# A change to a kernel

A Trainium2 kernel in Tile for eight cores. Each change is traced through the code before it is run; then its result is given, and at the end why.

## The inputs

From the reference program:

~~~python
D_MODEL = 2048
BATCH = 1
SEQ = 512
DEPTH = 1
GLA_HEADS = 4
GLA_DK = D_MODEL // 2 // GLA_HEADS
GLA_DV = D_MODEL // GLA_HEADS
GLA_GATE_RANK = 16
GLA_GATE_NORM = 16.0
GDN_HEADS = 16
GDN_DK = D_MODEL // GDN_HEADS
GDN_DV = D_MODEL // GDN_HEADS
CONV_K = 4
CHUNK = 64
N_BRANCH = 2
BRANCH_W = D_MODEL
NORM_EPS = 1e-6
LN_EPS = 1e-5
DEEPNORM_ALPHA = (2 * DEPTH) ** 0.25
DEEPNORM_BETA = (8 * DEPTH) ** -0.25
GLA_QK = GLA_HEADS * GLA_DK
GLA_V = GLA_HEADS * GLA_DV
GDN_QK = GDN_HEADS * GDN_DK
GDN_V = GDN_HEADS * GDN_DV
IN_SPLITS = (GLA_QK, GLA_QK, GLA_V, GLA_V, GLA_GATE_RANK,
             GDN_QK, GDN_QK, GDN_V, GDN_V, GDN_HEADS, GDN_HEADS,
             N_BRANCH * D_MODEL)
IN_IS_VALUE = (False, False, True, False, False,
               False, False, True, False, False, False,
               False)
IN_TOTAL = sum(IN_SPLITS)
CONV_CH = 2 * GDN_QK + GDN_V
kernel_name = "gla_gdn_gated_parallel_deepnorm_adaln"
_first_inputs = setup_float32
~~~

The reference program's inputs, by name, type and shape, before any split over the cores:

~~~text
x: bfloat16 [1, 512, 2048]
c: bfloat16 [1, 2048]
w_ada: bfloat16 [1, 2048, 6144]
b_ada: bfloat16 [1, 6144]
w_in: bfloat16 [1, 2048, 18480]
w_gk2: bfloat16 [1, 16, 1024]
b_gk2: bfloat16 [1, 1024]
conv_w: bfloat16 [1, 4, 6144]
a_log: bfloat16 [1, 16]
dt_bias: bfloat16 [1, 16]
gla_norm_w: bfloat16 [1, 512]
gdn_norm_w: bfloat16 [1, 128]
w_branch: bfloat16 [1, 2, 2048, 2048]
w_out: bfloat16 [1, 2048, 2048]
ln_g: bfloat16 [1, 2048]
ln_b: bfloat16 [1, 2048]
~~~

## The kernel

This version passes the check below.

~~~python
import math
import numpy as np
import ml_dtypes
import concourse.bass as bass
import concourse.tile as tile
from concourse import mybir
from concourse.kernels.custom_comms.mesh import tile_mesh_einops_device
BF = mybir.dt.bfloat16
F32 = mybir.dt.float32
U16 = mybir.dt.uint16
AF = mybir.ActivationFunctionType
ALU = mybir.AluOpType
GROUPS = [list(range(8))]
ALL8 = ("core_a", "core_b", "hbm")
HEAD4 = ("core_a", "core_b")
def input_shard_spec():
    return {
        "w_gk2": (None, None, HEAD4),
        "b_gk2": (None, HEAD4),
        "gla_norm_w": (None, "hbm"),
        "a_log": (None, ALL8),
        "dt_bias": (None, ALL8),
        "w_branch": (None, None, None, ALL8),
        "w_out": (None, None, ALL8),
    }
def _consts():
    s = np.arange(128)[:, None]
    t = np.arange(128)[None, :]
    cols = [np.eye(128)]
    for l in range(7):
        b = 1 << l
        cols.append(-1.0 * ((s // (2 * b) == t // (2 * b)) & (s % (2 * b) < b) & (t % (2 * b) >= b)))
    cols.append(1.0 * (t >= s))
    cols.append(1.0 * ((s < 64) & (t >= 64)))
    cols.append(1.0 * ((s // 64 == t // 64) & (s % 64 < 32) & (t % 64 >= 32)))
    cols.append(1.0 * ((s // 32 == t // 32) & (t >= s)))
    cb = np.concatenate(cols, axis=1).astype(ml_dtypes.bfloat16)
    cf = np.zeros((128, 128 + 2 + 256), np.float32)
    cf[:, 0:128] = np.eye(128)
    cf[64, 128] = 1.0
    cf[65, 129] = 1.0
    cf[64, 130:258] = 1.0
    cf[65, 258:386] = 1.0
    return cb, cf
class Ordered:
    def __init__(self, tc, eng):
        self._tc, self._eng, self.on, self._last = tc, eng, False, None
    def __getattr__(self, name):
        f = getattr(self._eng, name)
        if not self.on or not callable(f):
            return f
        def call(*args, **kw):
            one = f(*args, **kw)
            ins = getattr(one, "ins", None)
            if ins is not None:
                if self._last is not None:
                    self._tc.add_manual_dep(
                        ins, self._last,
                        mybir.DependencyInfo(mybir.DependencyClass.NoSync, mybir.DependencyReason.DATA),
                        reason="issue order",
                    )
                self._last = ins.name
            return one
        return call
    def last(self):
        return self._last
    def order(self, on):
        self.on, self._last = on, None
def issue_after(tc, one, prev):
    tc.add_manual_dep(
        one.ins, prev,
        mybir.DependencyInfo(mybir.DependencyClass.NoSync, mybir.DependencyReason.DATA),
        reason="issue order",
    )
def kernel(tc, ins, outs):
    nc = tc.nc
    out = outs[0]
    V, S, T, G, SP = Ordered(tc, nc.vector), Ordered(tc, nc.scalar), nc.tensor, nc.gpsimd, nc.sync
    pid = SP.partition_id()
    pida = S.partition_id()
    pidg = G.partition_id()
    from contextlib import ExitStack
    es = ExitStack()
    P1 = es.enter_context(tc.sbuf_pool(name="p1", bufs=1))
    PW = es.enter_context(tc.sbuf_pool(name="pw", bufs=2))
    PP = es.enter_context(tc.psum_pool(name="pp", bufs=2))
    PG = es.enter_context(tc.psum_pool(name="pg", bufs=4))
    PL = es.enter_context(tc.psum_pool(name="pl", bufs=2))
    DR = es.enter_context(tc.tile_pool(name="dr", bufs=1, space=bass.MemoryType.DRAM))
    def pproj():
        return PP.tile([128, 512], F32, tag="proj", name="proj")
    def pgd(dt=F32, shape=None):
        return PG.tile(shape or [128, 512], dt, tag="g", name="gk")
    def pla(dt=F32, shape=None):
        return PL.tile(shape or [128, 512], dt, tag="l", name="lk")
    def bt(name, tag="bft", bufs=5, shape=None):
        return PW.tile(shape or [128, 512], BF, tag=tag, bufs=bufs, name=name)
    def ft(name, tag="f32t", bufs=3, shape=None):
        return PW.tile(shape or [128, 512], F32, tag=tag, bufs=bufs, name=name)
    x = ins["x"]
    w_in = ins["w_in"]
    w_ada = ins["w_ada"]
    S.preload_act_table_set("natural_log_exp_and_others")
    cbn, cfn = _consts()
    cbd = nc.inline_tensor(cbn, name="cb_tab")
    seln = np.repeat((np.arange(8)[:, None] // 2 == np.arange(4)[None, :]) * 1.0, 128, axis=1).astype(ml_dtypes.bfloat16)
    seld = nc.inline_tensor(seln, name="sel_tab")
    cfd = nc.inline_tensor(cfn, name="cf_tab")
    cb = P1.tile([128, cbn.shape[1]], BF, name="cb")
    cf = P1.tile([128, cfn.shape[1]], F32, name="cf")
    c16 = P1.tile([16, 128], BF, name="c16")
    SP.dma_start(out=c16[:], in_=ins["c"][0, :].rearrange("(j p) -> j p", p=128))
    ident = cb[:, 0:128]
    def cblk(i):
        return cb[:, i * 128:(i + 1) * 128]
    identf = cf[:, 0:128]
    I2 = cf[64:66, 128:130]
    S.dma_start(out=cb[:, 0:128], in_=cbd[:, 0:128])
    brow = P1.tile([32, 128], BF, name="brow")
    S.dma_start(out=brow[:], in_=ins["b_ada"][0, 0:4096].rearrange("(j p) -> j p", p=128))
    wada = P1.tile([128, 2, 16, 256], BF, name="wada", tag="big_c")
    for sec in (1, 0):
        SP.dma_start(
            out=wada[:, sec],
            in_=w_ada[0, :, bass.ds(pid * 256 + sec * 2048, 256)].rearrange("(j p) c -> p j c", p=128),
        )
    xs = P1.tile([128, 4, 2048], BF, name="xs", tag="big_a")
    for i, n in ((0, 2), (2, 1), (3, 1)):
        SP.dma_start(out=xs[:, i:i + n], in_=x[0, i * 128:(i + n) * 128, :].rearrange("(a p) c -> p a c", p=128))
    rows = P1.tile([32, 128], BF, name="rows")
    G.memset(rows[:], 0.0)
    G.dma_start(out=rows[29:31], in_=ins["b_ada"][0, bass.ds(pidg * 256 + 4096, 256)].rearrange("(j p) -> j p", p=128))
    for si in range(3):
        G.dma_start(
            out=rows[si * 8:si * 8 + 8],
            in_=ins["conv_w"][0, :, bass.ds(pidg * 256 + si * 2048, 256)].rearrange("t (h c) -> t h c", h=2),
        )
    G.dma_start(out=rows[24:26], in_=ins["b_gk2"][0, :].rearrange("(h c) -> h c", h=2))
    G.dma_start(out=rows[26:28], in_=ins["gla_norm_w"][0, :].rearrange("(h c) -> h c", h=2))
    G.dma_start(out=rows[28:29], in_=ins["gdn_norm_w"][0:1, :])
    ones = P1.tile([128, 128], BF, name="ones")
    V.memset(ones[:], 1.0)
    def const_col(val, name):
        t = P1.tile([128, 1], F32, name=name)
        V.memset(t[:], val)
        return t
    eps6 = const_col(1e-6, "eps6")
    eps5 = const_col(1e-5, "eps5")
    ln16 = const_col(-math.log(16.0), "ln16")
    lnqk = const_col(-0.5 * math.log(128.0), "lnqk")
    zc = const_col(0.0, "zc")
    def sigm(e, src_ap):
        S.activation(e, src_ap, AF.Exp, scale=-1.0)
        V.tensor_scalar(e, e, 1e18, None, ALU.min)
    def silu_of(dst, src_ap, e, sb):
        sigm(e, src_ap)
        S.activation(sb, e, AF.Ln, bias=1.0)
        S.activation(sb, sb, AF.Exp, scale=-1.0)
        V.tensor_tensor(dst, src_ap, sb, ALU.mult)
    cs16 = P1.tile([16, 128], BF, name="cs16")
    ce = P1.tile([16, 128], F32, name="ce")
    silu_of(cs16[:], c16[:], ce[:], ce[:])
    pcs = pla(BF, [128, 16])
    T.transpose(pcs[:], cs16[:], ident[0:16, 0:16])
    cs = P1.tile([128, 16], BF, name="cs")
    V.tensor_copy(cs[:], pcs[:])
    pbr = pla(BF, [128, 32])
    T.transpose(pbr[:], brow[:], ident[0:32, 0:32])
    bcol = P1.tile([128, 8, 2, 2], F32, name="bcol")
    V.tensor_copy(bcol[:, :, 0], pbr[:, 0:16].rearrange("p (r i) -> p r i", i=2))
    V.tensor_scalar(bcol[:, :, 1], pbr[:, 16:32].rearrange("p (r i) -> p r i", i=2), 1.0, None, ALU.add)
    def ada_cols(wt_, secs, off, name):
        n = 2 * len(secs)
        pa = pla(F32, [128, n])
        for k, (sec, i) in enumerate([(s_, i_) for s_ in secs for i_ in range(2)]):
            for j in range(16):
                T.matmul(pa[:, k:k + 1], lhsT=wt_[:, sec, j, i * 128:(i + 1) * 128], rhs=cs[:, j:j + 1],
                         start=(j == 0), stop=(j == 15))
        asb = P1.tile([128, n], F32, name=name)
        if off is None:
            V.tensor_copy(asb[:], pa[:])
        else:
            V.tensor_tensor(asb[:], pa[:], pv[:, off:off + n], ALU.add)
        return asb
    asb = ada_cols(wada, [0, 1], None, "asb")
    ada = P1.tile([128, 8, 4], F32, name="ada")
    tile_mesh_einops_device(tc, ada[:], asb[:], repeat="R p c -> S p R c", replica_groups=GROUPS, stream="ada")
    SEC = dict(lq=0, lk=1024, lv=2048, lg=4096, lr=6144, dq=6160, dk=8208, dv=10256, dz=12304,
               db=14352, da=14368, ma=14384, mb=16432)
    RING = 5
    ring_count = [0]
    def ring(name, shape):
        t = P1.tile(shape, BF, name=name, tag="wr", bufs=RING)
        if ring_count[0] < RING:
            G.tensor_copy(t[0:1].rearrange("p a b -> p (a b)")[:, 0:1] if len(shape) == 3
                          else t[0:1].rearrange("p a b c -> p (a b c)")[:, 0:1], asb[0:1, 0:1])
        ring_count[0] += 1
        return t
    wt = {}
    def load_w(key, width, pieces=1):
        t = ring("w_" + key, [128, 16, width])
        n = 16 // pieces
        for k in range(pieces):
            SP.dma_start(
                out=t[:, k * n:(k + 1) * n],
                in_=w_in[0, k * n * 128:(k + 1) * n * 128, bass.ds(pid * width + SEC[key], width)].rearrange(
                    "(j p) c -> p j c", p=128),
            )
        wt[key] = t
    wl = ring("w_l", [128, 16, 256])
    for k in range(2):
        SP.dma_start(
            out=wl[:, 8 * k:8 * k + 8],
            in_=w_in[0, k * 1024:(k + 1) * 1024, bass.ds((pid % 2) * 1024 + (pid // 2) * 256, 256)].rearrange(
                "(j p) c -> p j c", p=128),
        )
    wsm = P1.tile([128, 16, 20], BF, name="wsm")
    G.tensor_copy(wsm[0:1, 0, 0:1], asb[0:1, 0:1])
    SP.dma_start(out=wsm[:, :, 0:16], in_=w_in[0, :, 6144:6160].rearrange("(j p) c -> p j c", p=128))
    SP.dma_start(out=wsm[:, :, 16:18],
                 in_=w_in[0, :, bass.ds(pid * 2 + 14352, 2)].rearrange("(j p) c -> p j c", p=128))
    SP.dma_start(out=wsm[:, :, 18:20],
                 in_=w_in[0, :, bass.ds(pid * 2 + 14368, 2)].rearrange("(j p) c -> p j c", p=128))
    load_w("dk", 256)
    load_w("dq", 256)
    SP.dma_start(out=cf[:], in_=cfd[:, :])
    sel8 = P1.tile([8, 128], BF, name="sel8")
    SP.dma_start(out=sel8[:], in_=seld[:, bass.ds((pid // 2) * 128, 128)])
    wg2 = P1.tile([16, 256], BF, name="wg2")
    SP.dma_start(out=wg2[:], in_=ins["w_gk2"][0])
    ald = P1.tile([128, 2, 2], BF, name="ald")
    SP.dma_start(out=ald[:, 0], in_=ins["a_log"][0:1, :].broadcast_to([128, 2]))
    SP.dma_start(out=ald[:, 1], in_=ins["dt_bias"][0:1, :].broadcast_to([128, 2]))
    load_w("dv", 256)
    SP.dma_start(out=cb[:, 128:], in_=cbd[:, 128:])
    for key in ("lv", "dz", "lg", "mb", "ma"):
        load_w(key, 256)
    wadg = ring("wadg", [128, 1, 16, 256])
    SP.dma_start(
        out=wadg[:, 0],
        in_=w_ada[0, :, bass.ds(pid * 256 + 4096, 256)].rearrange("(j p) c -> p j c", p=128),
    )
    wbr = {}
    for b in (1, 0):
        wbr[b] = ring(f"wbr{b}", [128, 16, 256])
        SP.dma_start(out=wbr[b][:], in_=ins["w_branch"][0, b].rearrange("(j p) c -> p j c", p=128))
    wo = ring("wo", [128, 16, 256])
    SP.dma_start(out=wo[:], in_=ins["w_out"][0].rearrange("(j p) c -> p j c", p=128))
    xr = P1.tile([128, 4, 256], BF, name="xr")
    SP.dma_start(out=xr[:], in_=x[0, :, bass.ds(pid * 256, 256)].rearrange("(j p) c -> p j c", p=128))
    lng = P1.tile([128, 256], BF, name="lng")
    lnb = P1.tile([128, 256], BF, name="lnb")
    for t_, nm in ((lng, "ln_g"), (lnb, "ln_b")):
        SP.dma_start(out=t_[:], in_=ins[nm][0:1, bass.ds(pid * 256, 256)].broadcast_to([128, 256]))
    xT = P1.tile([128, 16, 512], BF, name="xT", tag="xT")
    n = 0
    for i in range(4):
        for j4 in range(4):
            px = pgd(BF)
            for k in range(4):
                j = j4 * 4 + k
                T.transpose(px[:, k * 128:(k + 1) * 128], xs[:, i, j * 128:(j + 1) * 128], ident)
            dst = xT[:, j4 * 4:j4 * 4 + 4, i * 128:(i + 1) * 128]
            src = px[:].rearrange("p (k t) -> p k t", t=128)
            if n % 2 == 0:
                V.tensor_copy(dst, src)
            else:
                S.copy(dst, src)
            n += 1
    adb = P1.tile([128, 8, 2, 2], F32, name="adb")
    V.tensor_tensor(adb[:], ada[:].rearrange("p r (s i) -> p r s i", s=2), bcol[:], ALU.add)
    hT = xT
    for j in range(16):
        r, i = j // 2, j % 2
        if j % 4 != 3:
            V.tensor_scalar(hT[:, j], xT[:, j], adb[:, r, 1, i:i + 1], adb[:, r, 0, i:i + 1], ALU.mult, ALU.add)
        else:
            S.activation(hT[:, j], xT[:, j], AF.Identity, bias=adb[:, r, 0, i:i + 1], scale=adb[:, r, 1, i:i + 1])
    last_mm = [None]
    def projT(w, lo):
        ps = pproj()
        for j in range(16):
            last_mm[0] = T.matmul(ps[:], lhsT=w[:, j, lo:lo + 128], rhs=hT[:, j], start=(j == 0), stop=(j == 15))
        return ps
    qks = P1.tile([128, 2, 512], BF, name="qks", tag="ygdn")
    for hf in range(2):
        ps = projT(wl, hf * 128)
        S.copy(qks[:, hf], ps[:])
    qkd = DR.tile([8, 128, 1024], BF, name="qkd")
    tile_mesh_einops_device(tc, qkd[:], qks[:].rearrange("p a t -> p (a t)"), repeat="R p c -> S R p c",
                            replica_groups=GROUPS, stream="qk")
    qk = P1.tile([128, 2, 2, 512], BF, name="qk", tag="qk")
    for a_ in range(2):
        G.dma_start(out=qk[:, a_].rearrange("p h t -> p (h t)"),
                    in_=qkd[bass.ds((pidg // 2) * 2 + a_, 1), :, :].rearrange("o p c -> p (o c)"))
    prw = pla(BF, [128, 32])
    issue_after(tc, T.transpose(prw[:], rows[:], ident[0:32, 0:32]), last_mm[0].ins.name)
    pv = P1.tile([128, 32], F32, name="pv")
    V.tensor_copy(pv[:], prw[:])
    taps = pv[:, 0:24].rearrange("p (s t h) -> p s t h", s=3, t=4)
    act = {}
    items = [(1, "dk", 0), (1, "dk", 1), (0, "dq", 0), (0, "dq", 1), (2, "dv", 0), (2, "dv", 1)]
    cv = {}
    def conv_step(n):
        if n < 6:
            si, key, h = items[n]
            ps = projT(wt[key], h * 128)
            acc = ft("cacc", "f32t", 3)
            S.mul(acc[:], ps[:], taps[:, si, 3, h:h + 1])
        if 0 <= n - 1 < 6:
            S.activation(cv[n - 1]["sb"][:], cv[n - 1]["sb"][:], AF.Exp, scale=-1.0)
        if 0 <= n - 2 < 4:
            c = cv[n - 2]
            r = ft("rn", "f32t", 3)
            S.activation(r[:], c["pss"][:], AF.Ln, bias=eps6[:])
            rb = bt("rnb")
            S.activation(rb[:], r[:], AF.Exp, scale=-0.5, bias=(lnqk[:] if items[n - 2][1] == "dq" else zc[:]))
        if n < 6:
            accb = bt("accb", "accb", 2)
            for k in range(1, 4):
                dst = acc if k < 3 else accb
                V.scalar_tensor_tensor(dst[:, k:512], ps[:, 0:512 - k], taps[:, si, 3 - k, h:h + 1], acc[:, k:512],
                                       ALU.mult, ALU.add)
            G.tensor_copy(accb[:, 0:3], acc[:, 0:3])
            sb = bt("sgb")
            S.activation(sb[:], accb[:], AF.Exp, scale=-1.0)
        if 0 <= n - 1 < 6:
            c = cv[n - 1]
            _, key1, h1 = items[n - 1]
            y = (P1.tile([128, 512], BF, name=f"y{key1}{h1}", tag=f"yn{key1}{h1}") if key1 == "dv" else bt("y"))
            V.tensor_tensor(y[:], c["acc"][:], c["sb"][:], ALU.mult)
            c["y"] = y
        if n < 6:
            V.tensor_scalar(sb[:], sb[:], 1e18, None, ALU.min)
            S.activation(sb[:], sb[:], AF.Ln, bias=1.0)
            cv[n] = dict(acc=accb, sb=sb)
        if 0 <= n - 1 < 6:
            if key1 == "dv":
                act[key1, h1] = y
            else:
                sq = bt("sq")
                V.tensor_tensor(sq[:], y[:], y[:], ALU.mult)
                c["pss"] = pgd()
                T.matmul(c["pss"][:], lhsT=ones[:], rhs=sq[:], start=True, stop=True)
        if 0 <= n - 2 < 4:
            _, key2, h2 = items[n - 2]
            yn = P1.tile([128, 512], BF, name=f"yn{key2}{h2}", tag=f"yn{key2}{h2}")
            V.tensor_tensor(yn[:], cv[n - 2]["y"][:], rb[:], ALU.mult)
            act[key2, h2] = yn
    psm = pla(F32, [128, 4, 20])
    for c in range(4):
        for j in range(16):
            T.matmul(psm[:, c], lhsT=hT[:, j, c * 128:(c + 1) * 128], rhs=wsm[:, j, :], start=(j == 0), stop=(j == 15))
    smc = P1.tile([128, 4, 66], F32, name="smc")
    G.memset(smc[:], 0.0)
    V.tensor_copy(smc[:, :, 0:16], psm[:, :, 0:16])
    be = P1.tile([128, 4, 2], F32, name="be")
    sigm(be[:], psm[:, :, 16:18])
    S.activation(be[:], be[:], AF.Ln, bias=1.0)
    betc = smc[:, :, 32:34]
    S.activation(betc, be[:], AF.Exp, scale=-1.0)
    aldf = P1.tile([128, 2, 2], F32, name="aldf")
    V.tensor_copy(aldf[:], ald[:])
    nea = P1.tile([128, 2], F32, name="nea")
    S.activation(nea[:], aldf[:, 0], AF.Exp)
    az = P1.tile([128, 4, 2], F32, name="az")
    a1 = P1.tile([128, 4, 2], F32, name="a1")
    V.tensor_tensor(az[:], psm[:, :, 18:20], aldf[:, 1].unsqueeze(1).broadcast_to([128, 4, 2]), ALU.add)
    S.activation(a1[:], az[:], AF.Abs)
    S.activation(a1[:], a1[:], AF.Exp, scale=-1.0)
    S.activation(a1[:], a1[:], AF.Ln, bias=1.0)
    V.scalar_tensor_tensor(az[:], az[:], 0.0, a1[:], ALU.max, ALU.add)
    V.scalar_tensor_tensor(smc[:, :, 64:66], az[:], -1.0, nea[:].unsqueeze(1).broadcast_to([128, 4, 2]), ALU.mult, ALU.mult)
    prt = pla(F32, [66, 512])
    for c in range(4):
        T.transpose(prt[:, c * 128:(c + 1) * 128], smc[:, c], identf)
    lrT = P1.tile([16, 512], BF, name="lrT")
    S.copy(lrT[:], prt[0:16])
    rowt = P1.tile([66, 512], F32, name="rowt")
    cumr = rowt
    rst = P1.tile([128, 512], BF, name="rst")
    G.memset(rst[:], 1.0)
    G.memset(rst[:].rearrange("p (n c) -> p n c", c=128)[:, :, 0:1], 0.0)
    V.tensor_tensor_scan(cumr[64:66], rst[64:66], prt[64:66], 0.0, ALU.mult, ALU.add)
    pcc = pla(F32, [128, 8])
    for c in range(4):
        T.matmul(pcc[:, 2 * c:2 * c + 2], lhsT=cumr[64:66, c * 128:(c + 1) * 128], rhs=I2, start=True, stop=True)
    cols = P1.tile([128, 4, 2], F32, name="cols")
    V.tensor_copy(cols[:], pcc[:].rearrange("p (c h) -> p c h", h=2))
    cumc = cols
    V.order(True)
    S.order(True)
    for n in range(8):
        conv_step(n)
    conv_end = S.last()
    V.order(False)
    S.order(False)
    yg = P1.tile([128, 2, 512], BF, name="ygdn", tag="ygdn")
    gd = {}
    for h in range(2):
        qT, kT, vT = act["dq", h], act["dk", h], act["dv", h]
        pcb = pgd()
        T.matmul(pcb[:], lhsT=cf[64:66, 130 + h * 128:258 + h * 128], rhs=cumr[64:66, :], start=True, stop=True)
        cb3 = pcb[:].rearrange("p (c t) -> p c t", t=128)
        ecb = P1.tile([128, 512], BF, name=f"ecb{h}", tag=f"gs{h}")
        S.activation(ecb[:], pcb[:], AF.Exp)
        lastc = P1.tile([128, 4], F32, name=f"lastc{h}")
        V.tensor_copy(lastc[:], cb3[:, :, 127])
        glast = P1.tile([128, 4], F32, name=f"glast{h}")
        S.activation(glast[:], lastc[:], AF.Exp)
        dec = ft("dec", shape=[128, 4, 128])
        for c in range(4):
            V.tensor_scalar(dec[:, c], cb3[:, c], cumc[:, c, h:h + 1], 0.0, ALU.subtract, ALU.min)
        DT = bt("DT", shape=[128, 4, 128])
        S.activation(DT[:], dec[:], AF.Exp)
        ecol = P1.tile([128, 4], F32, name=f"ecol{h}")
        S.activation(ecol[:], cumc[:, :, h], AF.Exp)
        edec = P1.tile([128, 4], F32, name=f"edec{h}")
        V.tensor_tensor(edec[:], lastc[:], cumc[:, :, h], ALU.subtract)
        S.activation(edec[:], edec[:], AF.Exp)
        pq = pgd()
        pm = pgd()
        for c in range(4):
            sl = slice(c * 128, (c + 1) * 128)
            T.matmul(pq[:, sl], lhsT=kT[:, sl], rhs=qT[:, sl], start=True, stop=True)
            T.matmul(pm[:, sl], lhsT=kT[:, sl], rhs=kT[:, sl], start=True, stop=True)
        DTi = bt("DTi", shape=[128, 4, 128])
        G.tensor_tensor(DTi[:], DT[:], cblk(8).unsqueeze(1).broadcast_to([128, 4, 128]), ALU.mult)
        QKT = P1.tile([128, 4, 128], BF, name=f"QKT{h}")
        V.tensor_tensor(QKT[:], pq[:].rearrange("p (c t) -> p c t", t=128), DTi[:], ALU.mult)
        MT = P1.tile([128, 4, 128], BF, name=f"MT{h}", tag=f"MT{h}")
        for c in range(4):
            V.scalar_tensor_tensor(MT[:, c], pm[:, c * 128:(c + 1) * 128], betc[:, c, h:h + 1], DT[:, c], ALU.mult, ALU.mult)
        ptk = pgd(BF)
        ptv = pgd(BF)
        for c in range(4):
            sl = slice(c * 128, (c + 1) * 128)
            T.transpose(ptk[:, sl], kT[:, sl], ident)
            T.transpose(ptv[:, sl], vT[:, sl], ident)
        kbe = P1.tile([128, 4, 128], BF, name=f"kbe{h}", tag=f"kbe{h}")
        kde = P1.tile([128, 4, 128], BF, name=f"kde{h}")
        vb = P1.tile([128, 4, 128], BF, name=f"vb{h}")
        for c in range(4):
            sl = slice(c * 128, (c + 1) * 128)
            S.mul(kde[:, c], ptk[:, sl], edec[:, c:c + 1])
        V.tensor_tensor(kbe[:], ptk[:].rearrange("p (c t) -> p c t", t=128),
                        ecol[:].unsqueeze(2).broadcast_to([128, 4, 128]), ALU.mult)
        S.copy(vb[:], ptv[:].rearrange("p (c t) -> p c t", t=128))
        qd = P1.tile([128, 512], BF, name=f"qd{h}")
        G.tensor_tensor(qd[:], qT[:], ecb[:], ALU.mult)
        gd[h] = dict(MT=MT, QKT=QKT, kbe=kbe, kde=kde, vb=vb, qd=qd, glast=glast)
    idb = ident.unsqueeze(1).broadcast_to([128, 4, 128])
    XY = {}
    OM = {}
    for l in range(7):
        for h in range(2):
            O = PW.tile([128, 4, 128], BF, tag=f"O{h}", bufs=3, name="O")
            eng = V if l < 3 else G
            eng.tensor_tensor(O[:], gd[h]["MT"][:], cblk(1 + l).unsqueeze(1).broadcast_to([128, 4, 128]), ALU.mult)
            OM[h, l] = O
            if l == 0:
                Y = PW.tile([128, 4, 128], BF, tag=f"Y{h}", bufs=1, name="Y")
                V.tensor_tensor(Y[:], O[:], idb, ALU.add)
                pt = pgd(BF)
                for c in range(4):
                    T.transpose(pt[:, c * 128:(c + 1) * 128], Y[:, c], ident)
                X = PW.tile([128, 4, 128], BF, tag=f"X{h}", bufs=1, name="X")
                S.copy(X[:], pt[:].rearrange("p (c t) -> p c t", t=128))
                XY[h] = (X, Y)
    for l in range(1, 7):
        b = 1 << l
        lo = lambda t: t.rearrange("p (m two b) -> p m two b", two=2, b=b)[:, :, 0, :]
        hi = lambda t: t.rearrange("p (m two b) -> p m two b", two=2, b=b)[:, :, 1, :]
        for h in range(2):
            X, Y = XY[h]
            Xf, Yf = X[:].rearrange("p c t -> p (c t)"), Y[:].rearrange("p c t -> p (c t)")
            O = OM[h, l]
            pp = pgd()
            for c in range(4):
                T.matmul(pp[:, c * 128:(c + 1) * 128], lhsT=O[:, c], rhs=X[:, c], start=True, stop=True)
            Pm = PW.tile([128, 4, 128], BF, tag=f"Pm{h}", bufs=1, name="Pm")
            S.copy(Pm[:], pp[:].rearrange("p (c t) -> p c t", t=128))
            pxy = pgd()
            if l < 6:
                for c in range(4):
                    T.matmul(pxy[:, c * 64:(c + 1) * 64], lhsT=Y[:, c], rhs=lo(Pm[:, c]), start=True, stop=True)
            for c in range(4):
                T.matmul(pxy[:, 256 + c * 64:256 + (c + 1) * 64], lhsT=Pm[:, c], rhs=hi(Y[:, c]), start=True, stop=True)
            if l < 6:
                V.tensor_tensor(lo(Xf), pxy[:, 0:256].rearrange("p (m b) -> p m b", b=b), lo(Xf), ALU.add)
            V.tensor_tensor(hi(Yf), pxy[:, 256:512].rearrange("p (m b) -> p m b", b=b), hi(Yf), ALU.add)
    for h in range(2):
        D = gd[h]
        Y = XY[h][1]
        pwt = pgd()
        for c in range(4):
            T.matmul(pwt[:, c * 128:(c + 1) * 128], lhsT=D["kbe"][:, c], rhs=Y[:, c], start=True, stop=True)
        nwT = P1.tile([128, 4, 128], BF, name=f"nwT{h}", tag=f"MT{h}")
        S.mul(nwT[:], pwt[:].rearrange("p (c t) -> p c t", t=128), -1.0)
        D["nwT"], D["Y"] = nwT, Y
    po = {h: pgd() for h in range(2)}
    st = {}
    for c in range(4):
        for h in range(2):
            D = gd[h]
            sl = slice(c * 128, (c + 1) * 128)
            pr_ = pgd()
            T.matmul(pr_[:, 0:128], lhsT=D["Y"][:, c], rhs=D["vb"][:, c], start=True, stop=(c == 0))
            if c > 0:
                T.matmul(pr_[:, 0:128], lhsT=D["nwT"][:, c], rhs=st[h][:], start=False, stop=True)
            vn = PW.tile([128, 128], BF, tag=f"vn{h}", name="vn")
            V.tensor_scalar(vn[:], pr_[:, 0:128], betc[:, c, h:h + 1], None, ALU.mult)
            if c < 3:
                T.matmul(pr_[:, 128:256], lhsT=D["kde"][:, c], rhs=vn[:], start=True, stop=True)
                sn = PW.tile([128, 128], BF, tag=f"st{h}", name="st")
                if c == 0:
                    V.tensor_copy(sn[:], pr_[:, 128:256])
                else:
                    V.scalar_tensor_tensor(sn[:], st[h][:], D["glast"][:, c:c + 1], pr_[:, 128:256], ALU.mult, ALU.add)
            if c > 0:
                T.matmul(po[h][:, sl], lhsT=st[h][:], rhs=D["qd"][:, sl], start=True, stop=False)
            T.matmul(po[h][:, sl], lhsT=vn[:], rhs=D["QKT"][:, c], start=(c == 0), stop=True)
            if c < 3:
                st[h] = sn
    def inv_rms(pss, scale_ln, bias, r, rb):
        S.activation(r, pss, AF.Ln, bias=eps6[:], scale=scale_ln)
        S.activation(rb, r, AF.Exp, scale=-0.5, bias=bias)
    def gate_silu(ps, name, wcol):
        z = bt("zc", "zz", 2)
        S.copy(z[:], ps[:])
        o = P1.tile([128, 512], BF, name=name, tag=name)
        e = bt("ze", "ze", 2)
        sigm(e[:], z[:])
        S.activation(e[:], e[:], AF.Ln, bias=1.0)
        S.activation(e[:], e[:], AF.Exp, scale=-1.0)
        V.scalar_tensor_tensor(o[:], z[:], wcol, e[:], ALU.mult, ALU.mult)
        return o
    for h in range(2):
        zs = gate_silu(projT(wt["dz"], h * 128), f"zs{h}", pv[:, 28:29])
        sq = bt("sq")
        S.activation(sq[:], po[h][:], AF.Square)
        pss = pgd()
        T.matmul(pss[:], lhsT=ones[:], rhs=sq[:], start=True, stop=True)
        og = bt("og")
        V.tensor_tensor(og[:], po[h][:], zs[:], ALU.mult)
        r = ft("rn")
        rb = bt("rnb")
        inv_rms(pss[:], 1.0 / 128.0, zc[:], r[:], rb[:])
        V.tensor_tensor(yg[:, h], og[:], rb[:], ALU.mult)
    yga = P1.tile([128, 8, 1024], BF, name="yga", tag="big_a")
    tile_mesh_einops_device(tc, yga[:], yg[:].rearrange("p a t -> p (a t)"), repeat="R p c -> S p R c",
                            replica_groups=GROUPS, stream="yg")
    vv = P1.tile([128, 4, 256], BF, name="vv", tag="vv")
    for i in range(4):
        ps = pproj()
        for j in range(16):
            T.matmul(ps[:, 0:256], lhsT=hT[:, j, i * 128:(i + 1) * 128], rhs=wt["lv"][:, j, :], start=(j == 0), stop=(j == 15))
        S.copy(vv[:, i], ps[:, 0:256])
    L = {}
    for hf in range(2):
        pg = pla()
        T.matmul(pg[:], lhsT=wg2[:, hf * 128:(hf + 1) * 128], rhs=lrT[:], start=True, stop=True)
        bcol = pv[:, 24 + hf:25 + hf]
        l1 = ft("l1", "lf", 3)
        issue_after(tc, S.activation(l1[:], pg[:], AF.Abs, bias=bcol), conv_end)
        S.activation(l1[:], l1[:], AF.Exp, scale=-1.0)
        S.activation(l1[:], l1[:], AF.Ln, bias=1.0)
        m = ft("lm", "lf", 3)
        V.tensor_scalar(m[:], pg[:], bcol, 0.0, ALU.add, ALU.min)
        V.tensor_tensor(m[:], m[:], l1[:], ALU.subtract)
        cum = P1.tile([128, 512], F32, name=f"lcum{hf}", tag=f"lcum{hf}")
        V.tensor_tensor_scan(cum[:], rst[:], m[:], 0.0, ALU.mult, ALU.add)
        q, k = qk[:, 0, hf], qk[:, 1, hf]
        def unit(d, scale, src, name):
            e = bt("le", "lb", 4)
            S.activation(e[:], d, AF.Exp, scale=scale)
            o = P1.tile([128, 512], BF, name=f"{name}{hf}")
            (G if name in ("qh", "kd", "km") else V).tensor_tensor(o[:], src, e[:], ALU.mult)
            return o
        R = dict(cum=cum)
        R["qh"] = unit(cum[:], 1.0 / 16.0, q, "qh")
        c3 = cum[:].rearrange("p (n t) -> p n t", t=128)
        d = ft("ld", "lf", 3)
        V.tensor_tensor(d[:].rearrange("p (n t) -> p n t", t=128), c3[:, :, 127:128].broadcast_to([128, 4, 128]), c3, ALU.subtract)
        R["kd"] = unit(d[:], 1.0 / 16.0, k, "kd")
        gl = P1.tile([128, 4], F32, name=f"lgl{hf}")
        S.activation(gl[:], c3[:, :, 127], AF.Exp, scale=1.0 / 16.0)
        R["gl"] = gl
        for b in (64, 32):
            n = 256 // b
            c4 = cum[:].rearrange("p (n t) -> p n t", t=2 * b)
            d = ft("ld", "lf", 3)
            d4 = d[:].rearrange("p (n t) -> p n t", t=2 * b)
            ref = c4[:, :, b - 1:b].broadcast_to([128, n, b])
            V.tensor_tensor(d4[:, :, 0:b], ref, c4[:, :, 0:b], ALU.subtract)
            V.tensor_tensor(d4[:, :, b:2 * b], c4[:, :, b:2 * b], ref, ALU.subtract)
            e = bt("le", "lb", 4)
            S.activation(e[:], d[:], AF.Exp, scale=1.0 / 16.0)
            for nm, src in (("q", q), ("k", k)):
                o = P1.tile([128, 512], BF, name=f"{nm}{b}_{hf}")
                (G if nm == "k" else V).tensor_tensor(o[:], src, e[:], ALU.mult)
                R[f"{nm}{b}"] = o
        c5 = cum[:].rearrange("p (n t) -> p n t", t=32)
        d = ft("ld", "lf", 3)
        V.tensor_tensor(d[:].rearrange("p (n t) -> p n t", t=32), c5, c5[:, :, 15:16].broadcast_to([128, 16, 32]), ALU.subtract)
        R["qm"] = unit(d[:], 1.0 / 16.0, q, "qm")
        R["km"] = unit(d[:], -1.0 / 16.0, k, "km")
        L[hf] = R
    A = P1.tile([128, 4, 128], BF, name="lA", tag="yndq0")
    def attn(qn, kn):
        ps = pla()
        for c in range(4):
            sl = slice(c * 128, (c + 1) * 128)
            for hf in range(2):
                T.matmul(ps[:, sl], lhsT=L[hf][kn][:, sl], rhs=L[hf][qn][:, sl], start=(hf == 0), stop=(hf == 1))
        return ps[:].rearrange("p (c t) -> p c t", t=128)
    def bm(i):
        return cblk(i).unsqueeze(1).broadcast_to([128, 4, 128])
    p64 = attn("q64", "k64")
    V.tensor_tensor(A[:], p64, bm(9), ALU.mult)
    p32 = attn("q32", "k32")
    A2 = P1.tile([128, 4, 128], BF, name="lA2", tag="yndq1")
    V.tensor_tensor(A2[:], p32, bm(10), ALU.mult)
    V.tensor_tensor(A[:], A[:], A2[:], ALU.add)
    pmd = attn("qm", "km")
    for c in range(4):
        V.copy_predicated(A[:, c], cblk(11).bitcast(U16), pmd[:, c])
    kdt = {}
    for hf in range(2):
        pt = pla(BF)
        for c in range(4):
            sl = slice(c * 128, (c + 1) * 128)
            T.transpose(pt[:, sl], L[hf]["kd"][:, sl], ident)
        kdt[hf] = P1.tile([128, 4, 128], BF, name=f"kdt{hf}", tag=f"yndk{hf}")
        S.copy(kdt[hf][:], pt[:].rearrange("p (c t) -> p c t", t=128))
    SS = {}
    for hf in range(2):
        prev = None
        for c in range(3):
            pk = pla()
            T.matmul(pk[:, 0:256], lhsT=kdt[hf][:, c], rhs=vv[:, c], start=True, stop=True)
            s_ = P1.tile([128, 256], BF, name=f"S{hf}_{c}")
            if prev is None:
                V.tensor_copy(s_[:], pk[:, 0:256])
            else:
                V.scalar_tensor_tensor(s_[:], prev[:], L[hf]["gl"][:, c:c + 1], pk[:, 0:256], ALU.mult, ALU.add)
            SS[hf, c + 1] = s_
            prev = s_
    osb = {}
    sqs = {}
    for dv in range(2):
        ol = pla()
        for c in range(4):
            sl = slice(c * 128, (c + 1) * 128)
            if c > 0:
                for hf in range(2):
                    T.matmul(ol[:, sl], lhsT=SS[hf, c][:, dv * 128:(dv + 1) * 128], rhs=L[hf]["qh"][:, sl],
                             start=(hf == 0), stop=False)
            T.matmul(ol[:, sl], lhsT=vv[:, c, dv * 128:(dv + 1) * 128], rhs=A[:, c], start=(c == 0), stop=True)
        sq = bt("sq", "lb", 4)
        S.activation(sq[:], ol[:], AF.Square)
        sqs[dv] = sq
        osb[dv] = P1.tile([128, 512], BF, name=f"osb{dv}", tag=f"yndv{dv}")
        V.tensor_copy(osb[dv][:], ol[:])
    pssl = pla()
    for dv in range(2):
        T.matmul(pssl[0:1], lhsT=ones[:, 0:1], rhs=sqs[dv][:], start=(dv == 0), stop=(dv == 1))
    ssr = P1.tile([1, 512], BF, name="ssr", tag="lcum0")
    V.tensor_scalar(ssr[:], pssl[0:1], 1.0 / 256.0, None, ALU.mult)
    ss8 = P1.tile([8, 512], BF, name="ss8", tag="lrT")
    tile_mesh_einops_device(tc, ss8[:], ssr[:], repeat="R p c -> S (R p) c", replica_groups=GROUPS, stream="ss")
    yl = P1.tile([128, 4, 2, 128], BF, name="ygla", tag="ygla")
    og = {}
    for dv in range(2):
        gs = gate_silu(projT(wt["lg"], dv * 128), f"gs{dv}", pv[:, 26 + dv:27 + dv])
        og[dv] = bt("og", "lb", 4)
        V.tensor_tensor(og[dv][:], osb[dv][:], gs[:], ALU.mult)
    psr = pla()
    T.matmul(psr[:], lhsT=sel8[:], rhs=ss8[:], start=True, stop=True)
    r = ft("rn", "lf", 3)
    rb = bt("rnb", "lb", 4)
    inv_rms(psr[:], 1.0 / 512.0, ln16[:], r[:], rb[:])
    for dv in range(2):
        V.tensor_tensor(yl[:, :, dv], og[dv][:].rearrange("p (j t) -> p j t", t=128),
                        rb[:].rearrange("p (j t) -> p j t", t=128), ALU.mult)
    yla = P1.tile([128, 4, 8, 256], BF, name="yla", tag="big_c")
    with tc.collective(replica_groups=GROUPS, shared_outs=[yla[:]], sems=4, stream="yl") as cc:
        for j in range(4):
            cc.remote_dma_broadcast_einops(yla[:, j], yl[:, j].rearrange("p i t -> p (i t)"), remote_sem=cc.sems[j],
                                           repeat="R p c -> S p R c")
        for j in range(4):
            cc.wait_inc(cc.sems[j], 16, acquire=[yla[:, j]])
    gcol = ada_cols(wadg, [0], 29, "gcol")
    pgb = pla(F32, [128, 256])
    for i in range(2):
        T.matmul(pgb[:, i * 128:(i + 1) * 128], lhsT=gcol[:, i:i + 1].broadcast_to([128, 128]), rhs=identf,
                 start=True, stop=True)
    gateb = P1.tile([128, 256], F32, name="gateb")
    V.tensor_copy(gateb[:], pgb[:])
    mg = {}
    for key in ("mb", "ma"):
        mg[key] = P1.tile([128, 2, 512], BF, name=f"mg{key}", tag={"mb": "rowt", "ma": "vv"}[key])
        for i in range(2):
            ps = projT(wt[key], i * 128)
            e = bt("me", "ze", 2)
            sigm(e[:], ps[:])
            S.activation(e[:], e[:], AF.Ln, bias=1.0)
            S.activation(mg[key][:, i], e[:], AF.Exp, scale=-1.0)
    t1 = P1.tile([128, 2, 512], F32, name="t1", tag="qk")
    for i in range(2):
        ps = pproj()
        for kk in range(16):
            T.matmul(ps[:], lhsT=wbr[1][:, kk, i * 128:(i + 1) * 128],
                     rhs=yga[:, kk // 2, (kk % 2) * 512:(kk % 2 + 1) * 512], start=(kk == 0), stop=(kk == 15))
        V.tensor_tensor(t1[:, i], ps[:], mg["mb"][:, i], ALU.mult)
    lng8 = P1.tile([128, 256], BF, name="lng8")
    V.tensor_scalar(lng8[:], lng[:], 0.125, None, ALU.mult)
    m18 = P1.tile([128, 2], F32, name="m18")
    V.memset(m18[:, 0:1], -1.0)
    V.memset(m18[:, 1:2], 8.0)
    mall = P1.tile([128, 4, 8, 256], BF, name="mall", tag="xT")
    stall = P1.tile([128, 4, 8, 2], F32, name="stall")
    fa = P1.tile([128, 4, 8, 256], BF, name="fa", tag="big_a")
    NQ = 4
    with tc.collective(replica_groups=GROUPS, shared_outs=[mall[:], stall[:], fa[:]], sems=12, stream="tail") as cc:
        sem = cc.sems
        for j in range(NQ):
            ts = slice(j * 128, (j + 1) * 128)
            ps = pproj()
            for i in range(2):
                for kk in range(16):
                    T.matmul(ps[:, i * 128:(i + 1) * 128], lhsT=wbr[0][:, kk, i * 128:(i + 1) * 128],
                             rhs=yla[:, j, kk // 2, (kk % 2) * 128:(kk % 2 + 1) * 128],
                             start=(kk == 0), stop=(kk == 15))
            t0 = PW.tile([128, 2, 128], F32, tag="t0", bufs=1, name="t0")
            V.tensor_tensor(t0[:], ps[:, 0:256].rearrange("p (i t) -> p i t", i=2), mg["ma"][:, :, ts], ALU.mult)
            mq = P1.tile([128, 2, 128], BF, name=f"mq{j}", tag=["qm0", "km0", "q64_1", "k64_1"][j])
            V.tensor_tensor(mq[:], t0[:], t1[:, :, ts], ALU.add)
            cc.remote_dma_broadcast_einops(mall[:, j], mq[:].rearrange("p i t -> p (i t)"), remote_sem=sem[j],
                                           repeat="R p c -> S p R c")
        rr = {}
        def out_cols(j):
            cc.wait_inc(sem[j], 16, acquire=[mall[:, j]])
            ps = pproj()
            for kk in range(16):
                T.matmul(ps[:, 0:256], lhsT=mall[:, j, kk // 2, (kk % 2) * 128:(kk % 2 + 1) * 128], rhs=wo[:, kk],
                         start=(kk == 0), stop=(kk == 15))
            r = P1.tile([128, 256], F32, name=f"r{j}", tag=["q64_0", "k64_0", "q32_0", "k32_0"][j])
            V.tensor_tensor(r[:], ps[:, 0:256], gateb[:], ALU.mult)
            V.scalar_tensor_tensor(r[:], xr[:, j], 2.0 ** 0.25, r[:], ALU.mult, ALU.add)
            bs = PW.tile([128, 6], F32, tag="bs", name="bs")
            V.bn_stats(bs[:], r[:])
            mv = P1.tile([128, 2], F32, name=f"mv{j}")
            V.bn_aggr(mv[:], bs[:])
            V.scalar_tensor_tensor(mv[:, 1:2], mv[:, 0:1], mv[:, 0:1], mv[:, 1:2], ALU.mult, ALU.add)
            V.tensor_tensor(mv[:], mv[:], m18[:], ALU.mult)
            cc.remote_dma_broadcast_einops(stall[:, j], mv[:], remote_sem=sem[4 + j], repeat="R p c -> S p R c")
            V.tensor_tensor(r[:], r[:], lng[:], ALU.mult)
            rr[j] = r
        def normed(j):
            cc.wait_inc(sem[4 + j], 16, acquire=[stall[:, j]])
            r = rr[j]
            tot = PW.tile([128, 2], F32, tag="tot", name="tot")
            V.tensor_reduce(tot[:], stall[:, j].rearrange("p r c -> p c r"), mybir.AxisListType.X, ALU.add)
            nv = PW.tile([128, 1], F32, tag="nv", name="nv")
            V.scalar_tensor_tensor(nv[:], tot[:, 0:1], tot[:, 0:1], tot[:, 1:2], ALU.mult, ALU.subtract)
            rs = PW.tile([128, 1], F32, tag="rs", name="rs")
            S.activation(rs[:], nv[:], AF.Ln, bias=eps5[:], scale=-1.0 / 64.0)
            S.activation(rs[:], rs[:], AF.Exp, scale=-0.5)
            V.scalar_tensor_tensor(r[:], lng8[:], tot[:, 0:1], r[:], ALU.mult, ALU.add)
            fin = P1.tile([128, 256], BF, name=f"fin{j}", tag=["qm1", "km1", "q32_1", "k32_1"][j])
            V.scalar_tensor_tensor(fin[:], r[:], rs[:], lnb[:], ALU.mult, ALU.add)
            cc.remote_dma_broadcast_einops(fa[:, j], fin[:], remote_sem=sem[8 + j], repeat="R p c -> S p R c")
            cc.wait_inc(sem[8 + j], 16, acquire=[fa[:, j]])
            SP.dma_start(out=out[0, j * 128:(j + 1) * 128, :], in_=fa[:, j].rearrange("p r c -> p (r c)"))
        out_cols(0)
        out_cols(1)
        out_cols(2)
        normed(0)
        out_cols(3)
        normed(1)
        normed(2)
        normed(3)
    es.close()
~~~

## The check

Each version is built for the chip and then run in the instruction-level simulator with its race detector on. The run must end, and the outputs must be finite and agree with the reference within bounds. A version can fail by a data race, a semaphore race, a deadlock, NaN or inf, wrong values, a read of memory that it has not written, or a refusal by the build. The simulator fills memory that was never written with NaN and refuses most reads of bytes that still belong to an earlier tile. Tile gives a tile its slot at its first write; tiles of one tag take their slots in the order in which the code first writes them, while other ready work may be reordered; a deadlock over slots is found when the kernel is built.

## Change 1, to the kernel above

~~~diff
--- before.py
+++ after.py
@@ -5,6 +5,7 @@
 import concourse.tile as tile
 from concourse import mybir
 from concourse.kernels.custom_comms.mesh import tile_mesh_einops_device
+from concourse.replica_groups import get_cc_xor_peer_info
 BF = mybir.dt.bfloat16
 F32 = mybir.dt.float32
 U16 = mybir.dt.uint16
@@ -738,7 +739,7 @@
             V.tensor_tensor(mq[:], t0[:], t1[:, :, ts], ALU.add)
             cc.remote_dma_broadcast_einops(mall[:, j], mq[:].rearrange("p i t -> p (i t)"), remote_sem=sem[j],
                                            repeat="R p c -> S p R c")
-        rr = {}
+        rr, fins = {}, {}
         def out_cols(j):
             cc.wait_inc(sem[j], 16, acquire=[mall[:, j]])
             ps = pproj()
@@ -770,9 +771,7 @@
             V.scalar_tensor_tensor(r[:], lng8[:], tot[:, 0:1], r[:], ALU.mult, ALU.add)
             fin = P1.tile([128, 256], BF, name=f"fin{j}", tag=["qm1", "km1", "q32_1", "k32_1"][j])
             V.scalar_tensor_tensor(fin[:], r[:], rs[:], lnb[:], ALU.mult, ALU.add)
-            cc.remote_dma_broadcast_einops(fa[:, j], fin[:], remote_sem=sem[8 + j], repeat="R p c -> S p R c")
-            cc.wait_inc(sem[8 + j], 16, acquire=[fa[:, j]])
-            SP.dma_start(out=out[0, j * 128:(j + 1) * 128, :], in_=fa[:, j].rearrange("p r c -> p (r c)"))
+            fins[j] = fin
         out_cols(0)
         out_cols(1)
         out_cols(2)
@@ -781,4 +780,15 @@
         normed(1)
         normed(2)
         normed(3)
+        for arm in tc.SwitchCoreId([mybir.EngineType.Pool]):
+            rank = arm.logical % 8
+            to = [get_cc_xor_peer_info(arm.logical - rank + q, q, node_id_4=arm.node_id_4) for q in range(8)]
+            for j in range(NQ):
+                cc.remote_dma(fa[:, j, rank], fins[j][:], remote_sem=sem[8 + j], pid=to[rank].peer_pid,
+                              routing_id=to[rank].peer_routing_id, dma_engine_mask=to[rank].peer_dma_mask)
+            if rank == 0:
+                for j in range(NQ):
+                    cc.wait_inc(sem[8 + j], sum(bin(one.peer_dma_mask).count("1") for one in to), acquire=[fa[:, j]])
+        for j in range(NQ):
+            SP.dma_start(out=out[0, j * 128:(j + 1) * 128, :], in_=fa[:, j].rearrange("p r c -> p (r c)"))
     es.close()
~~~

### Trace

1. The diff, hunk by hunk.
 - Imports: `get_cc_xor_peer_info` is added.
 - `rr, fins = {}, {}`: a second Python dict, with no device memory.
 - In `normed`: the broadcast into `fa[:, j]`, the `wait_inc(sem[8 + j], 16, acquire=[fa[:, j]])` and the output DMA go. `fins[j] = fin` replaces them.
 - After the four `normed` calls: a per-core switch on Pool with four `cc.remote_dma` sends each into `fa[:, j, rank]`, waits under `if rank == 0`, then four output DMAs on SP outside the switch. It touches `fa` (tag `big_a`), `sem[8..11]` and the `fin` tiles.

2. Name check. `fins` is filled by `normed(0)`, `normed(1)`, `normed(2)`, `normed(3)`, all before the switch, so keys 0 to 3 exist. `NQ = 4` is defined above the `with`. `SP` and `out` are unchanged. No name is missing.

3. Are the `fin` tiles still alive when they are sent? Their tags are `qm1`, `km1`, `q32_1`, `k32_1`, one each, and pool P1 has `bufs=1`. Each is 256 bf16 = 512 bytes per partition inside a 1024-byte slot whose earlier tenant is an L tile. The L tags reused by `mq` are `qm0`, `km0`, `q64_1`, `k64_1`, and those reused by `r` are `q64_0`, `k64_0`, `q32_0`, `k32_0`. None collides with a `fin`, and no later tile takes those four tags. The sources are alive.

4. Shapes. `fa` is `[128, 4, 8, 256]`, so `fa[:, j, rank]` is `[128, 256]`, the shape and dtype of `fins[j][:]`. For j = 0, rank = 0 it is elements 0 to 255 of the row. For j = 2, rank = 3 it starts at 2·2048 + 3·256 = 4864. For j = 3, rank = 7 it starts at 6144 + 1792 = 7936 and ends at 8192. All stay inside the row.

5. Who receives? `to = [get_cc_xor_peer_info(arm.logical - rank + q, q, ...) for q in range(8)]` passes source core base + q and xor distance q. With base a multiple of 8, the named peer is (base + q) xor q = base.
 - q = 0: peer base, the core itself.
 - q = 3: base + 3 xor 3 = base.
 - q = 7: base + 7 xor 7 = base.
 So `to[rank]` is the route from this core to core 0 of the group. Every core sends its four blocks to rank 0 and to nobody else. The helper's body is left out, but its name and arguments, together with the wait being limited to `rank == 0`, agree on this reading.

6. Does rank 0 receive a full `fa`? Eight ranks each write one block of 256 columns for each j, giving 8 · 256 = 2048 elements. On rank 0 every byte of `fa[:, j]` has a writer. Its blocks do not overlap, so those writes do not race each other.

7. Does rank 0's wait count fit? The old total was 16 from eight senders, two each. The new threshold sums the set bits of the eight senders' `peer_dma_mask`, and each sender uses `dma_engine_mask=to[rank].peer_dma_mask`. If a remote DMA posts one increment for each engine of its mask, the sum is exactly the total. The increment rule of `cc.remote_dma` is not printed. The Trainium skill, in its DMA page, has each participating engine post its own +1 after its data and only the full count mean that all has landed, so a sum over engines is the natural total. Each j has its own semaphore, so a block for j = 1 cannot satisfy the wait for j = 0.

8. Could a send reach rank 0 while `yga` is still in use there? `fa` shares `big_a` with `xs` and `yga`, and the last readers of `yga` are the `wbr[1]` matmuls that feed `t1`. `fa` stays in `shared_outs` of the tail collective, whose entry covered the removed broadcast into the same bytes. In addition, a sender reaches its `fin` only after `wait_inc(sem[4 + j], 16, ...)`, which needs rank 0's own `mv`. That comes after an `out_cols` on rank 0, which needs rank 0's `mq`, which adds `t1`. The `t1` matmuls on rank 0 therefore precede any arriving `fa` block through a chain of data.

9. Deadlock on the removed waits? Previously `normed(0)` waited on `sem[8]` before `normed(1)`. Now all four semaphores are waited on at the end and only by rank 0. Every rank performs its sends in its arm before any wait there, and no sender depends on rank 0's `sem[8 + j]`. Nothing circular appears.

10. What do ranks 1 to 7 hold in `fa`? The removed lines were the only write of `fa` on those cores: `cc.remote_dma_broadcast_einops(fa[:, j], ...)` had repeated each block to every core. By step 5 the new sends go to rank 0 only. Nothing local writes `fa`: the sole remaining mentions are the tile call, `shared_outs`, the sends, the `acquire` and the output DMA. On rank 1, trip j = 0, `fa[:, 0]` has zero writers; the same holds for j = 1 and j = 3, and for rank 7.

11. Do ranks 1 to 7 nevertheless read it? The closing loop `for j in range(NQ): SP.dma_start(out=out[0, j * 128:(j + 1) * 128, :], in_=fa[:, j]...)` stands outside `for arm in tc.SwitchCoreId(...)` and outside `if rank == 0`. Every core executes it. A guard that would keep the seven other cores out is absent, and their `acquire` is absent too.

12. What are those bytes? `fa` is 4·8·256·2 = 16384 bytes per partition. `yga` is 8·1024·2 = 16384 bytes in the same `big_a` slot with one buffer. So on ranks 1 to 7 the DMA covers exactly the bytes last written as `yga`, never written as `fa`. The simulator refuses most reads of bytes that still belong to an earlier tile. Should listing `fa` in `shared_outs` count as taking the bytes over, they would either be unwritten or be stale GDN activations, finite and unrelated to the output. The first is the same fault, the second gives wrong values on those cores.

13. Could the check look at rank 0 alone? That would make the values harmless, but the refused read occurs while the program runs, independently of which output is compared.

14. Weighing. Rank 0's path holds together. The read of `fa` on ranks 1 to 7 has no writer on any schedule, so it is certain and met at the first output DMA. Wrong values are the runner-up, if stale bytes are let through. The forecast is a refused read of memory never written as `fa`.

Verdict before the run: it reads memory that it has not written, or goes out of bounds (chance of passing: 14 in 100).

### Result

The version read memory that it had not written, or went out of bounds.

~~~text
concourse.bass_interp.WorkerFailure: Worker process crashed during simulation: 2 (exit code 1), 3 (exit code 1), 4 (exit code 1), 5 (exit code 1), 6 (exit code 1), 7 (exit code 1), 8 (exit code 1)
Worker 2 raised RuntimeError: Attempt to read data for sbuf tensor fa_1877 (id: 276) accessed memory that's potentially conflicting with
- yga_1326 (line 551, id: 189)
(The other workers' errors are in this exception's `raised`, and on stderr.)
~~~

## Trying a fix

Steps 10 to 12 found this fault: workers 2 to 8 are ranks 1 to 7, `fa_1877` is their `fa` with no writer, and `yga_1326` is the earlier `big_a` tile. Rank 0 alone gathers, so its arm must hold the output DMAs, issued on Pool, the switched engine.

~~~diff
--- before.py
+++ after.py
@@ -790,5 +790,4 @@
                 for j in range(NQ):
                     cc.wait_inc(sem[8 + j], sum(bin(one.peer_dma_mask).count("1") for one in to), acquire=[fa[:, j]])
-        for j in range(NQ):
-            SP.dma_start(out=out[0, j * 128:(j + 1) * 128, :], in_=fa[:, j].rearrange("p r c -> p (r c)"))
+                    G.dma_start(out=out[0, j * 128:(j + 1) * 128, :], in_=fa[:, j].rearrange("p r c -> p (r c)"))
     es.close()
~~~

Only rank 0 now reads `fa`, and each read follows the count announced in the same arm, so the refused read is gone. The main risk is that the check compares the outputs of all cores: ranks 1 to 7 then leave `out` unwritten and NaN would appear. A smaller risk is the sum of mask bits as the count. Together these leave the odds near even. Chance of passing: 48 in 100.

The patched version passed the check.

The run confirms that no unwritten byte of `fa` is read once the output DMAs stand in rank 0's arm, and that the summed mask bits pass as the count. The forecast's risk of NaN from the other cores did not come about. The patch cures the fault and keeps the gather. It gives up the output DMAs on SP and any write of `out` on ranks 1 to 7; it was not run on a chip.

## Why change 1 failed

The deciding rule comes from the check: most reads of bytes that still belong to an earlier tile are refused, the output DMA's read of `fa` among them, and a tile owns its bytes on a core only when something writes it there. Before the change the broadcast protected the output reads, since it gave every core all eight blocks.

Listing `fa[:]` in `shared_outs` did not claim the bytes, and the padded wait after the join brings no data.

On a chip, those seven cores would copy stale `yga` bytes into their `out`. Whether anything uses those copies is not printed.

The trace in hindsight. Steps 10 to 12 decided it, and they hold.

Step 9 is false twice. "`normed(0)` waited on `sem[8]` before `normed(1)`": as called here `wait_inc` executes nothing, and in `normed` only the DMA reading `fa[:, 0]` waited on `sem[8]`. "waited on at the end and only by rank 0": the join pads the other arms, so reads after it wait for the largest count on every core. The `acquire` that step 11 calls absent is therefore absent only from the arms of ranks 1 to 7. Step 9's no-deadlock result stands.

Steps 5 and 7 rested on the unprinted helper and increment rule. The crash list, workers 2 to 8 without 1, supports step 5's destination, and the pass of the patched version supports both. Step 12's doubt is settled: `shared_outs` did not take the bytes over. Step 13 asked whether rank 0 alone might be looked at: the patched version passed with `out` unwritten by ranks 1 to 7, so the check did not need their copies.

To carry over. When a broadcast into a buffer becomes a send to one core, list which cores still run the later reads of that buffer, and find a writer on each of them: a count satisfied after a switch does not put data there.
